# A change to a kernel

A Trainium2 kernel in raw Bass. Each change is traced through the code before it is run; then its result is given, and at the end why.

## The inputs

From the reference program:

~~~python
D_MODEL = 1024
BATCH = 1
SEQ = 256
DEPTH = 2
MLA_HEADS = 8
MLA_Q_RANK = 256
MLA_KV_RANK = 128
MLA_NOPE = 64
MLA_ROPE = 32
MLA_V = 64
ROPE_THETA = 10000.0
GDN_HEADS = 4
GDN_DK = 128
GDN_DV = 128
GDN_CONV = 4
GDN_CHUNK = 64
FOX_HEADS = 8
FOX_DH = 64
FOX_FORGET_BIAS_MEAN = 2.0
N_BRANCH = 3
BRANCH_W = 512
Q_BLOCK = 128
N_EXPERTS = 16
N_GROUPS = 4
TOP_K = 2
GROUP_SCORE_TOPK = 2
D_EXPERT = 512
DN_ALPHA = (2 * DEPTH) ** 0.25
DN_BETA = (8 * DEPTH) ** -0.25
EPS = 1e-6
GDN_QKV = GDN_HEADS * (2 * GDN_DK + GDN_DV)
FOX_QKV = 3 * FOX_HEADS * FOX_DH
IN_SPLITS = (MLA_Q_RANK, MLA_KV_RANK, MLA_ROPE,
             GDN_QKV, GDN_HEADS * GDN_DV, GDN_HEADS, GDN_HEADS,
             FOX_QKV, FOX_HEADS,
             N_BRANCH * D_MODEL)
D_IN = sum(IN_SPLITS)
kernel_name = "hybrid_mla_gdn_fox_grouped_moe_deepnorm"
~~~

The reference program's inputs, by name, type and shape:

~~~text
x: float32 [1, 256, 1024]
positions: int32 [1, 256]
w_in: float32 [2, 1024, 7088]
mla_q_norm: float32 [2, 256]
mla_w_uq: float32 [2, 256, 768]
mla_kv_norm: float32 [2, 128]
mla_w_ukv: float32 [2, 128, 1024]
gdn_conv: float32 [2, 4, 1536]
gdn_a_log: float32 [2, 4]
gdn_dt_bias: float32 [2, 4]
gdn_out_norm: float32 [2, 128]
fox_f_bias: float32 [2, 8]
w_branch: float32 [2, 3, 512, 1024]
w_out: float32 [2, 1024, 1024]
ln1_g: float32 [2, 1024]
ln1_b: float32 [2, 1024]
router_w: float32 [1024, 16]
router_bias: float32 [16]
exp_w_gate: float32 [2, 16, 1024, 512]
exp_w_up: float32 [2, 16, 1024, 512]
exp_w_down: float32 [2, 16, 512, 1024]
ln2_g: float32 [2, 1024]
ln2_b: float32 [2, 1024]
~~~

## The kernel

This version passes the check below. Parts that the changes do not touch are left out, as marked.

~~~python
from contextlib import ExitStack
import concourse.bass as bass
# ... lines 3 to 8 stand in the diff
AX = mybir.AxisListType
P = 128
D, T, L = 1024, 256, 2
TT = T // P
DK = D // P
Q_RANK, KV_RANK, ROPE, NOPE, HV = 256, 128, 32, 64, 64
H = 8
QH = NOPE + ROPE
FXH = 64 + 16
GH, GC = 4, 64
CONV = 4
E, F = 16, 512
CAP = 64
BW, NB = 512, 3
ALPHA = float((2 * L) ** 0.25)
EPS = 1e-6
MLA_SCALE, FOX_SCALE, GDN_SCALE = QH ** -0.5, 64 ** -0.5, 128 ** -0.5
D_IN = 7088
NEG = -1e30
W_COLS = 520
LOADS = [("in", 0, 416), ("in", 416, 512), ("in", 928, 512), ("in", 1440, 512), ("in", 1952, 520),
         ("in", 2472, 512), ("in", 2984, 512), ("in", 3496, 520), ("uq", 0, 768), ("ukv", 0, 1024)]
LOADS += [("in", 4016 + 512 * i, 512) for i in range(6)]
LOADS += [("branch", n, 1024) for n in range(NB)]
LOADS += [("out", 512 * i, 512) for i in range(2)]
NSLOT = 3
PRE = len(LOADS)
assert PRE % NSLOT == 0
# ... lines 37 to 42 stand in the diff
C_ROT = C_CAUS + 384
C_SLOT = C_ROT + 128
C_MISC = C_SLOT + P
C_END = C_MISC + 32
PR = 2 + 1 + 1 + CONV * 12
R_QN, R_KVN, R_ON, R_CONV = 0, 2, 3, 4
# ... lines 49 to 83 left out
def interleaved():
# ... lines 85 to 94 left out
    att = []
# ... lines 96 to 108 left out
    for i in range(n):
        for seq in (groups, att, gates):
            for step in seq[i * len(seq) // n:(i + 1) * len(seq) // n]:
                if seq is gates and int(step[0][4:]) >= 16 and f"yd_{LEVELS[-1]}_1" not in out:
                    late.append(step)
                else:
                    while late and seq is gates:
                        out += late.pop(0)
                    out += step
# ... lines 118 to 125 stand in the diff
NBANK = 8
FIXED = {"XG0": 0, "XT0": 3, "Y0": 4, "Y1": 5, "Y2": 6, "Y3": 7}
BANK_ORDER = FRONT + MIX + BACK
BANK, BEFORE = {}, [0] * NBANK
for _i, _name in enumerate(BANK_ORDER + list(FIXED)):
    _b = FIXED.get(_name, _i % NBANK)
    BANK[_name] = (_b, BEFORE[_b])
    BEFORE[_b] += 1
EXPERT = {"GU": (2, 0), "XG": (0, 0), "HG": (1, 0), "XT": (3, 0), "DN": (0, 1)}
PER_EXPERT = [2, 1, 1, 1]
AFTER = [BEFORE[b] + E * (PER_EXPERT[b] if b < 4 else 0) for b in range(NBANK)]
# ... lines 137 to 143 stand in the diff
route_mask slots_ready moe_zero g_made gw_made silu_gate dense_done_sp lnp_loaded""".split()
def build(nc, x, positions, w_in, w_uq, w_ukv, w_branch, w_out, w_gate, w_up, w_down, router_w,
          param_rows, row_params, ln_params, consts, out):
    ctx = ExitStack()
    with ctx:
        def sb(name, shape, dt=F32):
# ... lines 150 to 161 stand in the diff
        fq = sb("fq", [P, H, T])
        fk = sb("fk", [P, H, T])
# ... lines 164 to 180 stand in the diff
        rw = sb("rw", [P, DK, E])
# ... lines 182 to 188 stand in the diff
        def carve(a, b):
            lo = carved[0]
            carved[0] += a * b
            return gdn_mem[:, lo:lo + a * b].rearrange("p (a b) -> p a b", b=b)
        pre = carve(12, T + 4)
        cv = carve(12, T)
        gA, gR, DEC, EGC, CT = carve(16, P), carve(16, P), carve(8, P), carve(8, P), carve(8, P)
        def slot_mem(s, rows, n):
            flat = W[:, s, 0:rows * n] if s < NSLOT else gdn_mem[:, (s - NSLOT) * DK * F:(s - NSLOT) * DK * F + rows * n]
            return flat.rearrange("p (k n) -> p k n", n=n)
# ... lines 199 to 207 left out
        preflat = gdn_mem[:, 0:12 * (T + 4)]
        Y, X, T1 = [preflat[:, 1024 * i:1024 * i + 1024].rearrange("p (a b) -> p a b", b=P) for i in range(3)]
# ... lines 210 to 215 stand in the diff
        lnp = fk[:, :, :].rearrange("p (t a) c -> p t (a c)", t=TT)
        gflat = gate_lo[:, :, :].rearrange("p a b -> p (a b)")
        xg, xgT, hs, hh, hg, oe = [gflat[:, 512 * i:512 * i + 512] for i in range(6)]
        G = gflat[:, 3072:3072 + TT * CAP].rearrange("p (t c) -> p t c", t=TT)
# ... lines 220 to 237 left out
        def misc(i, lo=0, hi=P, n=1):
            return cst[lo:hi, C_MISC + i:C_MISC + i + n]
        bank = [ctx.enter_context(nc.psum_tensor(f"bank{i}", [P, 512], F32)) for i in range(NBANK)]
        filled = [sem(f"filled{i}") for i in range(NBANK)]
        drained = [sem(f"drained{i}") for i in range(NBANK)]
        ev = {name: sem(name) for name in EVENTS}
        act_chain, dve_chain = sem("act_chain"), sem("dve_chain")
        w_loaded = [sem(f"w_loaded{i}") for i in range(2 * NSLOT)]
        w_free = [sem(f"w_free{i}") for i in range(2 * NSLOT)]
        gdn_mem_free, gdn_mem_seen = sem("gdn_mem_free"), sem("gdn_mem_seen")
        consts_loaded, x_loaded = sem("consts_loaded"), sem("x_loaded")
# ... lines 249 to 260 stand in the diff
                pe.wait_ge(drained[b], k)
            return bank[b]
        def full(name):
            return filled[BANK[name][0]]
        def free(name):
            return drained[BANK[name][0]]
        def arrived(eng, name):
            b, k = BANK[name]
            eng.wait_ge(filled[b], k + 1)
            return bank[b]
        def landed(eng, name):
            b, k = BANK[name]
            eng.wait_ge(drained[b], k + 1)
# ... lines 274 to 300 left out
        def _(sp):
# ... lines 302 to 309 left out
            with sp.Fori(0, L) as l:
# ... lines 311 to 328 left out
                with sp.Fori(0, PAIRS) as i:
                    for odd in range(2):
                        for m, (wt, n) in enumerate(((w_gate, F), (w_up, F), (w_down, D))):
                            s = m if odd else m + NSLOT
                            src = wt[bass.ds(l * E + i * 2 + odd, 1), :, :].rearrange("e (k p) n -> p (e k) n", p=P)
# ... lines 334 to 338 left out
                with sp.If(overflow(sp, l)):
                    with sp.Fori(0, E) as e:
                        for s, (wt, n) in enumerate(((w_gate, F), (w_up, F), (w_down, D))):
                            src = wt[bass.ds(l * E + e, 1), :, :].rearrange("e (k p) n -> p (e k) n", p=P)
                            dst = W[:, s, 0:src.shape[1] * n].rearrange("p (k n) -> p k n", n=n)
# ... lines 344 to 352 left out
        def _(pe):
            def group(o, pairs, release=None):
                for i, (a, b) in enumerate(pairs):
                    mm = pe.matmul(o, a, b, start=i == 0, stop=i == len(pairs) - 1)
                    if i == 0 and release is not None:
                        mm.then_inc(w_free[release], 1)
                return mm
# ... lines 360 to 368 left out
            with pe.Fori(0, L) as l:
                def weights(j, n):
                    s = j % NSLOT
                    pe.wait_ge(w_loaded[s], l * (16 * USES) + 16 * (j // NSLOT + 1))
                    rows = {J_UQ: 2, J_UKV: 1}.get(j, 4 if J_BR <= j < J_OUT else DK)
                    return W[:, s, 0:rows * n].rearrange("p (k n) -> p k n", n=n)
                def turn_x(kind, first):
                    for i in range(4):
                        t, k0 = i // 2, 4 * (i % 2)
                        o = claim(pe, f"{kind}{i}")
                        for k in range(k0, k0 + 4):
                            mm = turn(o[:, (k - k0) * P:(k - k0 + 1) * P], x_tok[:, t, k * P:(k + 1) * P],
# ... lines 381 to 438 stand in the diff
                    o = claim(pe, f"mq{i}")
                    for c in range(2):
                        h = 2 * i + c
                        mm = group(o[0:QH, c * T:(c + 1) * T], [(w[:, k, h * QH:(h + 1) * QH], c_n[:, k, :]) for k in range(2)])
                    mm.then_inc(full(f"mq{i}"), 1)
                for i in range(4):
                    landed(pe, f"mq{i}")
                    o = claim(pe, f"mr{i}")
                    pe.matmul(o[0:QH, :], cst[0:QH, C_ROT:C_ROT + QH],
                              mq[0:QH, 2 * i:2 * i + 2, :].rearrange("p a b -> p (a b)"),
                              start=True, stop=True).then_inc(full(f"mr{i}"), 1)
# ... lines 450 to 453 left out
                for i in range(4):
# ... lines 455 to 459 left out
                    mm.then_inc(full(f"mk{i}"), 1)
                wv = w[:, 0, :].rearrange("p (h c) -> p h c", c=P)[:, :, NOPE:P]
                for t in range(TT):
                    o = claim(pe, f"mv{t}")
                    pe.matmul(o[:, :].rearrange("p (h c) -> p h c", c=HV), c_n[:, 2, t * P:(t + 1) * P], wv,
                              start=True, stop=True).then_inc(full(f"mv{t}"), 1)
                pe.wait_ge(ev["small_ready"], 1)
                o = claim(pe, "fF")
                lf = small[:, 5, :, :]
                pe.matmul(o[64:80, 0:P], lf[:, 0, :], tri, start=True, stop=True).then_inc(w_free[J_UKV % NSLOT], 1)
                group(o[64:80, P:T], [(lf[:, 0, :], ones), (lf[:, 1, :], tri)]).then_inc(full("fF"), 1)
                def step_pe(name):
                    o = claim(pe, name)
# ... lines 473 to 481 stand in the diff
                        if a < H:
                            pe.wait_ge(ev["mq_ready"], h // 2 + 1)
                            landed(pe, f"mk{h // 2}")
                            if a == 0:
                                pe.wait_ge(ev["kr_ready"], 1)
                            q, k = mq[0:QH, h, :], mk[0:QH, h, :]
# ... lines 488 to 524 left out
                    elif name.startswith("gcb") or name.startswith("gbt"):
                        t = int(name[3:])
                        src, by = (gB, tri_bd) if name.startswith("gcb") else (bB, ident)
# ... lines 528 to 573 left out
                    elif name.startswith("vn"):
# ... lines 575 to 582 left out
                        for h in range(GH):
                            p = 4 * t + h
                            dst = o[r:r + 64, h * P:(h + 1) * P]
# ... lines 586 to 588 left out
                    elif name.startswith("ot"):
# ... lines 590 to 596 left out
                        for h in range(GH):
                            p = 4 * t + h
                            dst = o[:, h * 64:(h + 1) * 64]
# ... lines 600 to 614 left out
                    mm.then_inc(full(name), 1)
                for name in MIX:
                    step_pe(name)
                for n in range(NB):
# ... lines 619 to 622 left out
                    else:
                        for a in range(H):
                            landed(pe, f"O{a + (H if n else 0)}")
                    for i in range(4):
# ... lines 627 to 633 stand in the diff
                for i in range(2):
                    w = weights(J_OUT + i, 512)
                    for t in range(TT):
                        o = claim(pe, f"wo{i}_{t}")
                        group(o[:, :], [(merged[:, k, t * P:(t + 1) * P], w[:, k, :]) for k in range(DK)],
                              (J_OUT + i - 1) % NSLOT if t == 0 else None).then_inc(full(f"wo{i}_{t}"), 1)
# ... lines 640 to 739 left out
                with pe.If(overflow(pe, l)):
                    pe.drain().then_inc(dense_free[0], 1)
                    pe.sem_inc(dense_free[1], 1)
                    with pe.Fori(0, E) as e:
# ... lines 744 to 750 left out
                        for t in range(TT):
                            for s, kind in enumerate("GU"):
                                w = weights_d(s, DK, F)
                                o = claim_d(f"{kind}{t}")
                                release = 2 if (kind, t) == ("G", 0) else 0 if (kind, t) == ("U", 1) else None
# ... lines 756 to 778 left out
        def halves(ap, n=2):
            return ap.rearrange("p (a b) -> p a b", a=n)
        @block.scalar
        def _(act):
            act.wait_ge(rope_in, 1)
            act.activation(rope_s[64:96, :], rtmp[64:96, 0, :], ACT.Sin).then_inc(rope_sin, 1)
            act.activation(rtmp[64:96, 1, :], rtmp[64:96, 0, :], ACT.Abs).then_inc(rope_chain, 1)
            act.wait_ge(rope_chain, 1)
            act.activation(rope_c[64:96, :], rtmp[64:96, 1, :], ACT.Sin, scale=-1.0, bias=misc(28, 64, 96)).then_inc(rope_sin, 1)
            with act.Fori(0, L) as l:
                count = [0]
                def link(ins):
                    count[0] += 1
                    ins.then_inc(act_chain, 1)
                    act.wait_ge(act_chain, count[0])
                def turned(kind, i):
# ... lines 795 to 826 stand in the diff
                act.preload_act_table_set("natural_log_exp_and_others")
                o = arrived(act, "crms")
                act.activation(c_rstd[:, 0, :], o[:, 0:T], ACT.Ln, scale=1.0 / Q_RANK, bias=eps)
                act.activation(c_rstd[:, 1, :], o[:, T:2 * T], ACT.Ln, scale=1.0 / KV_RANK, bias=eps).then_inc(free("crms"), 1)
                landed(act, "crms")
                act.activation(c_rstd[:, 0:2, :], c_rstd[:, 0:2, :], ACT.Exp, scale=-0.5).then_inc(ev["crstd_ready"], 1)
                act.wait_ge(ev["rows_ready"], 1)
                act.activation(rl[:, 0:4], rl[:, 0:4], ACT.Exp).then_inc(ev["gexp_ready"], 1)
                act.wait_ge(ev["small_neg"], 1)
                link(act.activation(small[:, 2, :, :], small[:, 1, :, :], ACT.Exp))
                act.activation(small[:, 3, :, :], small[:, 2, :, :], ACT.Ln, bias=ones[:, 0:1]).then_inc(ev["small_ln"], 1)
                act.wait_ge(ev["small_ready"], 1)
                act.activation(small[:, 4, :, 4:8], small[:, 4, :, 4:8], ACT.Exp).then_inc(ev["beta_ready"], 1)
# ... lines 840 to 848 left out
                for i in range(2):
                    act.activation(gsq[:, 4 * i:4 * i + 4, :], cv[:, 4 * i:4 * i + 4, :], ACT.Square).then_inc(ev["gsq_ready"], 1)
                def exps(a):
                    landed(act, f"S{a}")
                    for i, (lo, hi) in enumerate(((0, P), (P, P + T))):
                        ins = act.activation(sm[:, a % 4, lo:hi], sm[:, a % 4, lo:hi], ACT.Exp, scale=-1.0,
                                             bias=att[:, 0, 2 * a + i:2 * a + i + 1], accum_out=att[:, 1, 2 * a + i:2 * a + i + 1])
                    ins.then_inc(ev["p_exp"], 1)
                def step_act(name):
                    if name.startswith("gate"):
                        c = int(name[4:])
                        if c == 16:
                            arrived(act, f"yd_{LEVELS[-1]}_1")
# ... lines 862 to 867 stand in the diff
                    elif name.startswith("PT"):
                        a = int(name[2:])
                        if a == 2 * H - PT_LAG:
                            exps(2 * H - 1)
                        o = arrived(act, name)
                        act.activation(pt[:, a % 2, :], o[:, 0:384], ACT.Copy).then_inc(free(name), 1)
                    elif name.startswith("gn"):
                        i = int(name[2:])
                        o = arrived(act, name)
                        act.activation(grstd[:, 2 * i:2 * i + 2, :], halves(o[:, :]), ACT.Ln, bias=eps).then_inc(free(name), 1)
                        landed(act, name)
                        if i < 2:
                            ins = act.activation(grstd[:, 2 * i:2 * i + 2, :], grstd[:, 2 * i:2 * i + 2, :], ACT.Exp,
                                                 scale=-0.5, bias=misc(30))
                        else:
                            ins = act.activation(grstd[:, 2 * i:2 * i + 2, :], grstd[:, 2 * i:2 * i + 2, :], ACT.Exp, scale=-0.5)
# ... lines 884 to 893 left out
                    elif name.startswith("tx") or name.startswith("t1_"):
                        t = int(name[-1])
                        o = arrived(act, name)
                        dst = (X if name.startswith("tx") else T1)[:, 4 * t:4 * t + 4, :]
                        act.activation(dst, halves(o[:, :], 4), ACT.Copy).then_inc(free(name), 1)
                    elif name.startswith("wt"):
                        t = int(name[2:])
                        o = arrived(act, name)
                        act.activation(WT[:, 4 * t:4 * t + 4, :], halves(o[:, :], 4), ACT.Copy, scale=-1.0).then_inc(free(name), 1)
                    elif name.startswith("vn"):
                        r = 64 * (int(name[2:]) % 2)
                        o = arrived(act, name)
                        act.activation(vn[r:r + 64, :], o[r:r + 64, :], ACT.Copy).then_inc(free(name), 1)
                    elif name.startswith("gr"):
                        i = int(name[2:])
# ... lines 909 to 915 stand in the diff
                                       bias=eps).then_inc(free(name), 1)
                        landed(act, name)
                        act.activation(DEC[:, 4 * i:4 * i + 4, :], DEC[:, 4 * i:4 * i + 4, :], ACT.Exp,
                                       scale=-0.5).then_inc(ev["orstd_ready"], 1)
                def row_exp(t):
                    act.wait_ge(ev["decay_diff"], t + 1)
                    o = arrived(act, f"gcb{t}")
                    act.activation(EGC[:, 4 * t:4 * t + 4, :], halves(o[:, :], 4), ACT.Exp).then_inc(free(f"gcb{t}"), 1)
# ... lines 924 to 980 left out
        def _(dve):
# ... lines 982 to 1006 left out
            with dve.Fori(0, L) as l:
                count = [0]
                def link(ins):
                    count[0] += 1
                    ins.then_inc(dve_chain, 1)
                    dve.wait_ge(dve_chain, count[0])
                dve.tensor_copy(pc[:, :], pcols_all[:, bass.ds(l * PR, PR)])
                link(dve.tensor_copy(rl[:, :], rowb[:, bass.ds(l * 16, 16)]))
                dve.sem_inc(ev["rows_ready"], 1)
                def turned(kind, i):
# ... lines 1017 to 1043 stand in the diff
                landed(dve, "gab")
                landed(dve, "ff")
                dve.scalar_tensor_tensor(small[:, 1, :, :], small[:, 0, :, :], -1.0, small[:, 0, :, :],
                                         ALU.mult, ALU.min).then_inc(ev["small_neg"], 1)
                dve.wait_ge(ev["crstd_ready"], 1)
                landed(dve, "cq")
                landed(dve, "ckv")
                for i in range(3):
                    dve.scalar_tensor_tensor(c_n[:, i, :], c_raw[:, i, :], pc[:, i:i + 1], c_rstd[:, i // 2, :],
                                             ALU.mult, ALU.mult).then_inc(ev["cn_ready"], 1)
                dve.wait_ge(ev["small_ln"], 1)
# ... lines 1055 to 1061 left out
                def spread(dst, cols, done):
                    dve.tensor_copy(dst.rearrange("p (t h) c -> p t h c", t=TT),
                                    small[:, 4, :, cols:cols + 4].unsqueeze(3).broadcast_to([P, TT, 4, P])).then_inc(ev[done], 1)
# ... lines 1065 to 1067 left out
                for i in range(4):
                    o = arrived(dve, f"mr{i}")
                    q = mq[64:96, 2 * i:2 * i + 2, :]
                    dve.tensor_tensor(rtmp[64:96, :, :], halves(o[64:96, :]), both(rope_s), ALU.mult).then_inc(free(f"mr{i}"), 1)
                    link(dve.tensor_tensor(q, q, both(rope_c), ALU.mult))
                    dve.tensor_tensor(q, q, rtmp[64:96, :, :], ALU.add).then_inc(ev["mq_ready"], 1)
                    dve.wait_ge(ev["mq_ready"], i + 1)
                o = arrived(dve, "mkr")
                dve.tensor_tensor(rtmp[64:96, 0, :], o[64:96, 0:T], rope_s[64:96, :], ALU.mult).then_inc(free("mkr"), 1)
                link(dve.tensor_tensor(kr[64:96, 1, :], kr[64:96, 0, :], rope_c[64:96, :], ALU.mult))
                dve.tensor_tensor(kr[64:96, 1, :], kr[64:96, 1, :], rtmp[64:96, 0, :], ALU.add).then_inc(ev["kr_turned"], 1)
                o = arrived(dve, "fF")
                dve.tensor_scalar(fe[64:80, 0, :], o[64:80, 0:T], misc(2, 64, 80), misc(3, 64, 80), ALU.mult, ALU.add)
                dve.tensor_scalar(fe[64:80, 1, :], o[64:80, 0:T], misc(3, 64, 80), misc(2, 64, 80), ALU.mult, ALU.add)\
                   .then_inc(free("fF"), 1)
                def rows4(ap):
                    return ap.unsqueeze(2).broadcast_to([P, 4, P])
                def masks4(ap, n=8):
                    return ap.unsqueeze(1).broadcast_to([P, n, P])
                def probabilities(a):
                    dve.wait_ge(ev["p_exp"], a + 1)
                    link(dve.reciprocal(att[:, 2, 2 * a:2 * a + 2], att[:, 1, 2 * a:2 * a + 2]))
                    for i, (lo, hi) in enumerate(((0, P), (P, P + T))):
                        ins = dve.tensor_scalar(sm[:, a % 4, lo:hi], sm[:, a % 4, lo:hi],
# ... lines 1092 to 1098 stand in the diff
                        o = arrived(dve, name)
                        scale = MLA_SCALE if a < H else 1.0
                        for i, (lo, hi) in enumerate(((0, P), (P, P + T))):
                            ins = dve.tensor_tensor_reduce(sm[:, a % 4, lo:hi], o[:, lo:hi],
                                                           causal[:, 0:P] if i == 0 else causal[:, P:P + T],
                                                           -scale, 3e38, ALU.add, ALU.min, att[:, 0, 2 * a + i:2 * a + i + 1])
                        ins.then_inc(free(name), 1)
                        if a >= 2:
                            probabilities(a - 2)
                    elif name.startswith("PT"):
                        a = int(name[2:]) + PT_LAG + 1
                        if a - 2 in (2 * H - 2, 2 * H - 1):
                            probabilities(a - 2)
                    elif name[0] == "O":
# ... lines 1113 to 1119 stand in the diff
                        q = cv[:, 2 * i:2 * i + 2, :]
                        dve.tensor_tensor(q, q, grstd[:, 2 * i:2 * i + 2, :], ALU.mult).then_inc(ev["qk_ready"], 1)
                        if i == 3:
# ... lines 1123 to 1125 left out
                    elif name == "gcc":
# ... lines 1127 to 1129 left out
                        dve.tensor_tensor(tex[:, 0, :, :], gcc[:, :, 4:8], gcc[:, :, 0:4], ALU.subtract).then_inc(ev["tok_diff"], 1)
# ... lines 1131 to 1162 left out
                    elif name == "tk1" or name == "tv1":
                        arrived(dve, name)
                        for t in range(TT):
                            o = arrived(dve, f"{name[:2]}{t}")
                            if name == "tk1":
                                dve.tensor_tensor(RK[:, 4 * t:4 * t + 4, :], halves(o[:, :], 4), rows4(tex[:, 3, t, :]), ALU.mult)
                                ins = dve.tensor_tensor(KD[:, 4 * t:4 * t + 4, :], halves(o[:, :], 4), rows4(tex[:, 2, t, :]), ALU.mult)
                            else:
                                ins = dve.tensor_tensor(RV[:, 4 * t:4 * t + 4, :], halves(o[:, :], 4),
                                                        rows4(small[:, 4, t, 4:8]), ALU.mult)
                            ins.then_inc(free(f"{name[:2]}{t}"), 1)
                    elif name[:3] in ("xd_", "yd_"):
                        t = int(name[-1])
                        dst = (X if name[0] == "x" else Y)[:, 4 * t:4 * t + 4, :]
                        o = arrived(dve, name)
                        if name.startswith("xd_2_"):
                            landed(dve, f"tx{t}")
                        dve.tensor_tensor(dst, dst, halves(o[:, :], 4), ALU.subtract).then_inc(free(name), 1)
# ... lines 1181 to 1187 stand in the diff
                            last = EGC[:, 4 * t:4 * t + 4, r + 63]
                            link(dve.tensor_tensor(state[:, :, :], state[:, :, :], rows4(last), ALU.mult))
                    elif name.startswith("su"):
                        o = arrived(dve, name)
                        if name == "su0":
                            dve.tensor_copy(state[:, :, :], halves(o[:, :], 4)).then_inc(free(name), 1)
# ... lines 1194 to 1200 stand in the diff
                            link(dve.scalar_tensor_tensor(part, part, pc[:, R_ON:R_ON + 1],
                                                          DEC[:, 4 * i:4 * i + 4, :].rearrange("p a b -> p (a b)"), ALU.mult, ALU.mult))
                            dve.tensor_tensor(part, part, zs[:, 2 * i:2 * i + 2, :].rearrange("p a b -> p (a b)"), ALU.mult)\
# ... lines 1204 to 1206 left out
                for n in range(NB):
                    for i in range(4):
# ... lines 1209 to 1214 left out
                        else:
# ... lines 1216 to 1218 left out
                            ins = dve.tensor_tensor(m, m, halves(brtmp[:, i % 2, :]), ALU.add)
# ... lines 1220 to 1405 left out
~~~

## The check

Each version is built for the chip and then run in the instruction-level simulator with its race detector on. The run must end, and the outputs must be finite and agree with the reference within bounds. A version can fail by a data race, a semaphore race, a deadlock, NaN or inf, wrong values, a read of memory that it has not written, or a refusal by the build. The simulator fills memory that was never written with NaN and refuses most reads of bytes that still belong to an earlier tile.

## Change 1, to the kernel above

~~~diff
--- before.py
+++ after.py
@@ -3,6 +3,7 @@
 import numpy as np
 from concourse import mybir
 F32 = mybir.dt.float32
+F32R = mybir.dt.float32r
 I32 = mybir.dt.int32
 ALU = mybir.AluOpType
 ACT = mybir.ActivationFunctionType
@@ -37,6 +38,21 @@
 PAIRS = E // 2
 USES = PRE // NSLOT + PAIRS
 J_UQ, J_UKV, J_GATE, J_BR, J_OUT = 8, 9, 10, 16, 19
+N_FRONT = 8
+PIECES = []
+for _j in list(range(N_FRONT)) + list(range(J_GATE, J_BR)):
+    _n = LOADS[_j][2]
+    PIECES += [(_j, c, P) for c in range(0, _n - _n % P, P)]
+    PIECES += [(_j, _n - _n % P, _n % P)] if _n % P else []
+PIECE = {(j, c): i for i, (j, c, n) in enumerate(PIECES)}
+def hi_place(i):
+    j, c, n = PIECES[i]
+    if j < N_FRONT:
+        return ("front", c // P) if n == P else ("small", 1)
+    return "small", c // P % 2
+HI_BEFORE = {}
+for _i in range(len(PIECES)):
+    HI_BEFORE[_i] = max((k for k in range(_i) if hi_place(k) == hi_place(_i)), default=None)
 C_ID, C_TRIBD, C_ONES, C_ONESBD, C_TRI, C_LVL = 0, 128, 256, 384, 512, 640
 LEVELS = (1, 2, 4, 8, 16, 32)
 C_CAUS = C_LVL + 128 * len(LEVELS)
@@ -118,8 +134,8 @@
     assert not late
     return out
 MIX = interleaved()
-FRONT = [f"xa{i}" for i in range(4)] + ["cq", "ckv"] + [f"gp{i}" for i in range(6)] + ["gz0", "gz1", "gab"] + \
-    ["fq0", "fq1", "fk0", "fk1", "fv0", "fv1", "ff", "crms"] + [f"mq{i}" for i in range(4)] + \
+FRONT = [f"xa{i}" for i in range(4)] + ["cq", "ckv"] + [f"gp{i}" for i in range(6)] + ["gz0", "gz1", "abT"] + \
+    ["fq0", "gab", "fq1", "fk0", "fk1", "fv0", "fv1", "fT", "crms", "ff"] + [f"mq{i}" for i in range(4)] + \
     [f"mr{i}" for i in range(4)] + ["mkr"] + [f"mk{i}" for i in range(4)] + ["mv0", "mv1", "fF"]
 BACK = [f"br{n}_{j}" for n in range(NB) for j in range(4)] + [f"wo{h}_{t}" for h in range(2) for t in range(TT)] + \
     [f"xb{i}" for i in range(4)] + ["rt", "rp"]
@@ -137,7 +153,7 @@
 DENSE = {"G0": (0, 0), "U0": (1, 0), "G1": (2, 0), "U1": (3, 0), "HT0": (4, 0), "HT1": (5, 0),
          "D0_0": (6, 0), "D0_1": (7, 0), "D1_0": (6, 1), "D1_1": (7, 1)}
 PER_DENSE = [1, 1, 1, 1, 1, 1, 2, 2]
-EVENTS = """rows_ready pad_zero conv_ready silu_ready crstd_ready cn_ready small_neg small_ln gexp_ready small_ready
+EVENTS = """xh_ready hi_made lo_made hi_used rows_ready pad_zero conv_ready silu_ready crstd_ready cn_ready small_neg small_ln gexp_ready small_ready
 beta_ready fext_ready mq_ready kr_turned kr_ready gsq_ready grstd_ready qk_ready gb_ready bb_ready
 tok_diff tok_exp decay_diff decay_min decay_exp decay_ready  qd_ready y_first ct_ready
 osq_ready orstd_ready og_ready p_exp p_ready gates_sig merged_ready ln_in ln_sum ln_negmean ln_sq ln_rstd x_normed
@@ -150,12 +166,17 @@
             return ctx.enter_context(nc.sbuf_tensor(name, shape, dt))
         def sem(name):
             return ctx.enter_context(nc.semaphore(name))
-        W = sb("W", [P, NSLOT, DK * W_COLS])
+        with nc.sbuf_tensor("W", [P, NSLOT, DK * W_COLS], F32) as W, nc.sbuf_tensor("xT", [P, DK, T], F32) as xT, \
+                nc.sbuf_tensor("gate_lo", [P, 16, T], F32) as gate_lo:
+            pass
+        W_lo = sb("W_lo", [P, NSLOT, DK * W_COLS], F32R)
+        xh = sb("xh", [P, DK, T], F32R)
+        hi_front = sb("hi_front", [P, DK, 4 * P], F32R)
         cst = sb("cst", [P, C_END])
         x_tok = sb("x_tok", [P, TT, D])
-        xT = sb("xT", [P, DK, T])
-        gate_lo = sb("gate_lo", [P, 16, T])
-        oT = sb("oT", [P, NB, 4, T])
+        xl = sb("xl", [P, DK, T], F32R)
+        w_hi = sb("w_hi", [P, 2, DK, P], F32R)
+        o_mla = sb("o_mla", [P, 4, T])
         mq = sb("mq", [P, H, T])
         mk = sb("mk", [P, H, T])
         mv = sb("mv", [P, TT, 512])
@@ -164,17 +185,13 @@
         fv = sb("fv", [P, TT, 512])
         kr = sb("kr", [P, 2, T])
         rtmp = sb("rtmp", [P, 2, T])
-        fe = sb("fe", [P, 2, T])
         rope_c = sb("rope_c", [P, T])
         rope_s = sb("rope_s", [P, T])
         zs = sb("zs", [P, 4, T])
         gdn_mem = sb("gdn_mem", [P, 12 * (T + 4) + 12 * T + 7 * 1024])
-        vn = sb("vn", [P, 512])
-        state = sb("state", [P, 4, P])
         sm = sb("sm", [P, 4, 384])
         pt = sb("pt", [P, 2, 384])
         pcols_all = sb("pcols_all", [P, L * PR])
-        prow = sb("prow", [P, P])
         pc = sb("pc", [P, PR])
         rowb = sb("rowb", [P, L * 16 + E])
         rl = sb("rl", [P, 16])
@@ -182,7 +199,7 @@
         small = sb("small", [P, 6, TT, 16])
         gcc = sb("gcc", [P, TT, 8])
         tex = sb("tex", [P, 4, TT, 4])
-        att = sb("att", [P, 4, 32])
+        att = sb("att", [P, 3, 32])
         lnst = sb("lnst", [P, 8])
         over_flag = sb("over_flag", [P, 1], I32)
         carved = [0]
@@ -210,6 +227,12 @@
         gate_hi = preflat[:, 1024:3072].rearrange("p (a b) -> p a b", b=T)
         KD = cv[:, 4:8, :].rearrange("p a (b c) -> p (a b) c", c=P)
         RV = cv[:, 8:12, :].rearrange("p a (b c) -> p (a b) c", c=P)
+        fe = rtmp
+        prow = sm[:, 0, 0:P]
+        abT, fT = sm[0:8, 0, 0:T], sm[0:8, 1, 0:T]
+        vn = mq[:, 0:2, :].rearrange("p a b -> p (a b)")
+        state = mq[:, 2:4, :].rearrange("p a (b c) -> p (a b) c", c=P)
+        oT = [o_mla, mk[:, 4:8, :], mv[:, :, :].rearrange("p t (a c) -> p (t a) c", c=T)]
         merged = mq
         brtmp = mk[:, 0:4, :].rearrange("p (a b) c -> p a (b c)", b=2)
         res = fq[:, :, :].rearrange("p (t a) c -> p t (a c)", t=TT)
@@ -249,12 +272,21 @@
         rows_turned, pcols_ready = sem("rows_turned"), sem("pcols_ready")
         rope_chain, rope_in, rope_sin, rope_ready = sem("rope_chain"), sem("rope_in"), sem("rope_sin"), sem("rope_ready")
         dve_start = sem("dve_start")
+        load_seen = sem("load_seen")
         over_known, over_seen = sem("over_known"), sem("over_seen")
         dense_loaded = [sem(f"dense_loaded{i}") for i in range(NSLOT)]
         dense_free = [sem(f"dense_free{i}") for i in range(NSLOT)]
         layer_done, layer_seen, layer_go, stored = sem("layer_done"), sem("layer_seen"), sem("layer_go"), sem("stored")
-        def view(name):
-            return bank[BANK[name][0]]
+        def hi_half(i):
+            kind, b = hi_place(i)
+            n = PIECES[i][2]
+            return hi_front[:, :, b * P:b * P + n] if kind == "front" else w_hi[:, b, :, 0:n]
+        def piece_of_w(i):
+            j, c, n = PIECES[i]
+            return slot_mem(j % NSLOT, DK, LOADS[j][2])[:, :, c:c + n]
+        def lo_half(i, cols=None):
+            j, c, n = PIECES[i]
+            return W_lo[:, j % NSLOT, 0:DK * LOADS[j][2]].rearrange("p (k n) -> p k n", k=DK)[:, :, c:c + (cols or n)]
         def claim(pe, name):
             b, k = BANK[name]
             if k:
@@ -381,58 +413,74 @@
                                       first if i == 0 and k == 0 else None)
                         mm.then_inc(full(f"{kind}{i}"), 1)
                 turn_x("xa", 2)
-                for i in range(4):
-                    landed(pe, f"xa{i}")
-                def project(o, w, c, m, release=None):
-                    return group(o, [(w[:, k, c:c + m], xT[:, k, :]) for k in range(DK)], release)
-                def project_tok(o, w, c, n, t, release=None):
-                    return group(o, [(xT[:, k, t * P:(t + 1) * P], w[:, k, c:c + n]) for k in range(DK)], release)
-                w = weights(0, 416)
-                o = claim(pe, "cq")
-                project(o[:, 0:T], w, 0, P)
-                project(o[:, T:2 * T], w, P, P).then_inc(full("cq"), 1)
+                pe.wait_ge(ev["xh_ready"], 4)
+                def product(o, i, release=None):
+                    hi, lo = hi_half(i), lo_half(i)
+                    pe.wait_ge(ev["hi_made"], i + 1)
+                    for k in range(DK):
+                        mm = pe.matmul(o, hi[:, k, :], xh[:, k, :], start=k == 0, stop=False)
+                        if k == 0 and release is not None:
+                            mm.then_inc(w_free[release], 1)
+                    if i == 0:
+                        for b in range(4):
+                            landed(pe, f"xa{b}")
+                    for k in range(DK):
+                        mm = pe.matmul(o, hi[:, k, :], xl[:, k, :], start=False, stop=False)
+                    mm.then_inc(ev["hi_used"], 1)
+                    pe.wait_ge(ev["lo_made"], i + 1)
+                    for k in range(DK):
+                        mm = pe.matmul(o, lo[:, k, :], xh[:, k, :], start=False, stop=k == DK - 1)
+                    return mm
+                def pair(name, i, release=None):
+                    o = claim(pe, name)
+                    product(o[:, 0:T], i, release)
+                    product(o[:, T:2 * T], i + 1).then_inc(full(name), 1)
+                pair("cq", 0)
                 o = claim(pe, "ckv")
-                project(o[:, 0:T], w, 2 * P, P)
-                project(o[64:96, T:2 * T], w, 3 * P, ROPE).then_inc(full("ckv"), 1)
+                product(o[:, 0:T], 2)
+                product(o[0:ROPE, T:2 * T], 3).then_inc(full("ckv"), 1)
                 for i in range(6):
                     j = 1 + i // 2
-                    w = weights(j, 512)
-                    o = claim(pe, f"gp{i}")
-                    for c in range(2):
-                        mm = project(o[:, c * T:(c + 1) * T], w, ((2 * i + c) % 4) * P, P,
-                                     (j - 1) % NSLOT if i % 2 == 0 and c == 0 else None)
-                    mm.then_inc(full(f"gp{i}"), 1)
-                w = weights(4, 520)
+                    pair(f"gp{i}", PIECE[j, 2 * P * (i % 2)], (j - 1) % NSLOT if i % 2 == 0 else None)
                 for i in range(2):
-                    o = claim(pe, f"gz{i}")
-                    for c in range(2):
-                        mm = project(o[:, c * T:(c + 1) * T], w, (2 * i + c) * P, P, 3 % NSLOT if i == c == 0 else None)
-                    mm.then_inc(full(f"gz{i}"), 1)
-                o = claim(pe, "gab")
-                for t in range(TT):
-                    mm = project_tok(o[:, 8 * t:8 * t + 8], w, 512, 8, t)
-                mm.then_inc(full("gab"), 1)
-                for j, kind in ((5, "fq"), (6, "fk")):
-                    w = weights(j, 512)
-                    for i in range(2):
-                        o = claim(pe, f"{kind}{i}")
-                        for c in range(2):
-                            mm = project(o[:, c * T:(c + 1) * T], w, (2 * i + c) * P, P,
-                                         (j - 1) % NSLOT if i == c == 0 else None)
-                        mm.then_inc(full(f"{kind}{i}"), 1)
-                w = weights(7, 520)
+                    pair(f"gz{i}", PIECE[4, 2 * P * i], 3 % NSLOT if i == 0 else None)
+                o = claim(pe, "abT")
+                product(o[0:8, 0:T], PIECE[4, 512]).then_inc(full("abT"), 1)
+                def turn_small(name, src, turned_from):
+                    landed(pe, turned_from)
+                    o = claim(pe, name)
+                    for t in range(TT):
+                        mm = pe.transpose(o[:, 8 * t:8 * t + 8], src[:, t * P:(t + 1) * P], cst[0:8, C_ID:C_ID + 8])
+                    mm.then_inc(full(name), 1)
+                pair("fq0", PIECE[5, 0], 4 % NSLOT)
+                turn_small("gab", abT, "abT")
+                pair("fq1", PIECE[5, 2 * P])
+                for i in range(2):
+                    pair(f"fk{i}", PIECE[6, 2 * P * i], 5 % NSLOT if i == 0 else None)
+                first = PIECE[7, 0]
+                whi, wlo = hi_front, lo_half(first, 512)
+                pe.wait_ge(ev["lo_made"], first + 4)
                 for t in range(TT):
                     o = claim(pe, f"fv{t}")
-                    project_tok(o[:, :], w, 0, 512, t, 6 % NSLOT if t == 0 else None).then_inc(full(f"fv{t}"), 1)
-                o = claim(pe, "ff")
-                for t in range(TT):
-                    mm = project_tok(o[:, 8 * t:8 * t + 8], w, 512, 8, t)
-                mm.then_inc(full("ff"), 1)
+                    tok = slice(t * P, (t + 1) * P)
+                    for k in range(DK):
+                        mm = pe.matmul(o[:, :], xh[:, k, tok], whi[:, k, :], start=k == 0, stop=False)
+                        if t == k == 0:
+                            mm.then_inc(w_free[6 % NSLOT], 1)
+                        mm = pe.matmul(o[:, :], xl[:, k, tok], whi[:, k, :], start=False, stop=False)
+                    if t == 1:
+                        mm.then_inc(ev["hi_used"], 4)
+                    for k in range(DK):
+                        mm = pe.matmul(o[:, :], xh[:, k, tok], wlo[:, k, :], start=False, stop=k == DK - 1)
+                    mm.then_inc(full(f"fv{t}"), 1)
+                o = claim(pe, "fT")
+                product(o[0:8, 0:T], PIECE[7, 512]).then_inc(full("fT"), 1)
                 landed(pe, "cq")
                 landed(pe, "ckv")
                 o = claim(pe, "crms")
                 group(o[:, 0:T], [(ones, c_sq[:, 0, :]), (ones, c_sq[:, 1, :])], 7 % NSLOT)
                 group(o[:, T:2 * T], [(ones, c_sq[:, 2, :])]).then_inc(full("crms"), 1)
+                turn_small("ff", fT, "fT")
                 w = weights(J_UQ, 768)
                 pe.wait_ge(ev["cn_ready"], 3)
                 for i in range(4):
@@ -473,9 +521,7 @@
                     if name.startswith("gate"):
                         c = int(name[4:])
                         j = J_GATE + c // 4
-                        w = weights(j, 512)
-                        mm = project(o[:, 0:T], w, (c % 4) * P, P,
-                                     (j - 1) % NSLOT if c % 4 == 0 and c > 0 else None)
+                        mm = product(o[:, 0:T], PIECE[j, (c % 4) * P], (j - 1) % NSLOT if c % 4 == 0 and c > 0 else None)
                     elif name[0] == "S" and name[1:].isdigit():
                         a = int(name[1:])
                         h = a % H
@@ -627,7 +673,7 @@
                         o = claim(pe, f"br{n}_{i}")
                         for c in range(2):
                             m = 2 * i + c
-                            mm = group(o[:, c * T:(c + 1) * T], [(w[:, k, m * P:(m + 1) * P], oT[:, n, k, :]) for k in range(4)],
+                            mm = group(o[:, c * T:(c + 1) * T], [(w[:, k, m * P:(m + 1) * P], oT[n][:, k, :]) for k in range(4)],
                                        (j - 1) % NSLOT if m == 0 else None)
                         mm.then_inc(full(f"br{n}_{i}"), 1)
                 pe.wait_ge(ev["merged_ready"], 4)
@@ -795,32 +841,59 @@
                     t, k0 = i // 2, 4 * (i % 2)
                     o = arrived(act, f"{kind}{i}")
                     act.activation(xT[:, k0:k0 + 4, t * P:(t + 1) * P], halves(o[:, :], 4), ACT.Copy).then_inc(free(f"{kind}{i}"), 1)
-                turned("xa", 0)
-                turned("xa", 2)
+                def make_hi(*pieces):
+                    for i in pieces:
+                        j, c, n = PIECES[i]
+                        if c == 0:
+                            act.wait_ge(w_loaded[j % NSLOT], l * (16 * USES) + 16 * (j // NSLOT + 1))
+                            act.sem_inc(load_seen, 1)
+                        if HI_BEFORE[i] is not None:
+                            act.wait_ge(ev["hi_used"], HI_BEFORE[i] + 1)
+                        act.activation(hi_half(i), piece_of_w(i), ACT.Copy).then_inc(ev["hi_made"], 1)
+                make_hi(0)
+                for i in range(4):
+                    t, k0 = i // 2, 4 * (i % 2)
+                    o = arrived(act, f"xa{i}")
+                    act.activation(xh[:, k0:k0 + 4, t * P:(t + 1) * P], halves(o[:, :], 4), ACT.Copy)\
+                       .then_inc(ev["xh_ready"], 1)
+                make_hi(1, 2, 3)
                 o = arrived(act, "cq")
                 act.activation(c_raw[:, 0:2, :], halves(o[:, :]), ACT.Copy)
                 act.activation(c_sq[:, 0:2, :], halves(o[:, :]), ACT.Square).then_inc(free("cq"), 1)
+                make_hi(PIECE[1, 0], PIECE[1, P])
                 o = arrived(act, "ckv")
                 act.activation(c_raw[:, 2, :], o[:, 0:T], ACT.Copy)
-                act.activation(kr[64:96, 0, :], o[64:96, T:2 * T], ACT.Copy)
+                act.activation(kr[64:96, 0, :], o[0:ROPE, T:2 * T], ACT.Copy)
                 act.activation(c_sq[:, 2, :], o[:, 0:T], ACT.Square).then_inc(free("ckv"), 1)
+                make_hi(PIECE[1, 2 * P], PIECE[1, 3 * P])
                 act.wait_ge(ev["pad_zero"], 1)
                 for i in range(6):
                     o = arrived(act, f"gp{i}")
                     act.activation(pre[:, 2 * i:2 * i + 2, 3:3 + T], halves(o[:, :]), ACT.Copy).then_inc(free(f"gp{i}"), 1)
+                    first = PIECE[2 + i // 2, 2 * P * (i % 2)]
+                    make_hi(first, first + 1)
+                make_hi(PIECE[4, 512])
                 for i in range(2):
                     o = arrived(act, f"gz{i}")
                     act.activation(zs[:, 2 * i:2 * i + 2, :], halves(o[:, :]), ACT.Silu).then_inc(free(f"gz{i}"), 1)
-                for kind, dst, scale in (("fq", fq, FOX_SCALE), ("fk", fk, 1.0)):
+                    make_hi(PIECE[5, 2 * P * i], PIECE[5, 2 * P * i + P])
+                o = arrived(act, "abT")
+                act.activation(abT, o[0:8, 0:T], ACT.Copy).then_inc(free("abT"), 1)
+                for kind, dst, scale, j in (("fq", fq, FOX_SCALE, 6), ("fk", fk, 1.0, 7)):
                     for i in range(2):
                         o = arrived(act, f"{kind}{i}")
                         for r in range(2):
                             ins = act.activation(dst[0:64, 4 * i + r:4 * i + r + 3:2, :], halves(o[64 * r:64 * r + 64, :]),
                                                  ACT.Copy, scale=scale)
                         ins.then_inc(free(f"{kind}{i}"), 1)
+                        make_hi(PIECE[j, 2 * P * i], PIECE[j, 2 * P * i + P])
+                make_hi(PIECE[7, 512], PIECE[J_GATE, 0])
                 for t in range(TT):
                     o = arrived(act, f"fv{t}")
                     act.activation(fv[:, t, :], o[:, :], ACT.Copy).then_inc(free(f"fv{t}"), 1)
+                o = arrived(act, "fT")
+                act.activation(fT, o[0:8, 0:T], ACT.Copy).then_inc(free("fT"), 1)
+                make_hi(PIECE[J_GATE, P])
                 for i in range(3):
                     act.wait_ge(ev["conv_ready"], i + 1)
                     act.activation(cv[:, 4 * i:4 * i + 4, :], cv[:, 4 * i:4 * i + 4, :], ACT.Silu).then_inc(ev["silu_ready"], 1)
@@ -862,6 +935,8 @@
                             landed(act, f"xd_{LEVELS[-2]}_1")
                         o = arrived(act, name)
                         act.activation(gate_tile(c), o[:, 0:T], ACT.Copy).then_inc(free(name), 1)
+                        if c + 2 < 24:
+                            make_hi(PIECE[J_GATE, 0] + c + 2)
                     elif name[0] == "S" and name[1:].isdigit():
                         if int(name[1:]) > 0:
                             exps(int(name[1:]) - 1)
@@ -909,7 +984,7 @@
                         if i == 0:
                             landed(act, "ot3")
                             landed(act, "su2")
-                            act.activation(EGC[:, :, :].rearrange("p (a b) c -> p a (b c)", b=2), oT[:, 1, :, :],
+                            act.activation(EGC[:, :, :].rearrange("p (a b) c -> p a (b c)", b=2), oT[1],
                                            ACT.Square).then_inc(ev["osq_ready"], 1)
                         o = arrived(act, name)
                         act.activation(DEC[:, 4 * i:4 * i + 4, :], halves(o[:, :], 4), ACT.Ln, scale=1.0 / P,
@@ -1017,27 +1092,42 @@
                     t, k0 = i // 2, 4 * (i % 2)
                     o = arrived(dve, f"{kind}{i}")
                     dve.tensor_copy(xT[:, k0:k0 + 4, t * P:(t + 1) * P], halves(o[:, :], 4)).then_inc(free(f"{kind}{i}"), 1)
-                turned("xa", 1)
-                turned("xa", 3)
-                def conv(i):
-                    landed(dve, f"gp{2 * i}")
-                    landed(dve, f"gp{2 * i + 1}")
+                for i in range(4):
+                    t, k0 = i // 2, 4 * (i % 2)
+                    dve.wait_ge(ev["xh_ready"], i + 1)
+                    o = arrived(dve, f"xa{i}")
+                    part = (slice(None), slice(k0, k0 + 4), slice(t * P, (t + 1) * P))
+                    dve.tensor_tensor(xl[part], halves(o[:, :], 4), xh[part].bitcast(F32), ALU.subtract).then_inc(free(f"xa{i}"), 1)
+                def make_lo(*pieces):
+                    for i in pieces:
+                        dve.wait_ge(ev["hi_made"], i + 1)
+                        dve.tensor_tensor(lo_half(i), piece_of_w(i), hi_half(i).bitcast(F32), ALU.subtract).then_inc(ev["lo_made"], 1)
+                def conv(i, j):
+                    if j == 0:
+                        landed(dve, f"gp{2 * i}")
+                        landed(dve, f"gp{2 * i + 1}")
+                    for c in range(4 * i, 4 * i + 4):
+                        tap = pc[:, R_CONV + 12 * j + c:R_CONV + 12 * j + c + 1]
+                        if j == 0:
+                            ins = dve.tensor_scalar(cv[:, c, :], pre[:, c, 0:T], tap, None, ALU.mult)
+                        else:
+                            ins = dve.scalar_tensor_tensor(cv[:, c, :], pre[:, c, j:j + T], tap, cv[:, c, :], ALU.mult, ALU.add)
+                    if j < CONV - 1:
+                        link(ins)
+                    else:
+                        ins.then_inc(ev["conv_ready"], 1)
+                make_lo(*range(PIECE[3, 0]))
+                for i in range(3):
                     for j in range(CONV):
-                        for c in range(4 * i, 4 * i + 4):
-                            tap = pc[:, R_CONV + 12 * j + c:R_CONV + 12 * j + c + 1]
-                            if j == 0:
-                                ins = dve.tensor_scalar(cv[:, c, :], pre[:, c, 0:T], tap, None, ALU.mult)
-                            else:
-                                ins = dve.scalar_tensor_tensor(cv[:, c, :], pre[:, c, j:j + T], tap, cv[:, c, :], ALU.mult, ALU.add)
-                        if j < CONV - 1:
-                            link(ins)
-                    ins.then_inc(ev["conv_ready"], 1)
-                for i in range(3):
-                    conv(i)
+                        make_lo(PIECE[3 + i, j * P])
+                        conv(i, j)
+                    if i == 1:
+                        make_lo(PIECE[4, 512])
                 o = arrived(dve, "gab")[:, 0:16].rearrange("p (t c) -> p t c", t=TT)
                 dve.scalar_tensor_tensor(small[:, 0, :, 0:4], o[:, :, 0:4], -1.0,
                                          rl[:, 4:8].unsqueeze(1).broadcast_to([P, TT, 4]), ALU.mult, ALU.subtract)
                 dve.tensor_copy(small[:, 0, :, 4:8], o[:, :, 4:8]).then_inc(free("gab"), 1)
+                make_lo(*range(PIECE[6, 0], PIECE[J_GATE, P]))
                 o = arrived(dve, "ff")[:, 0:16].rearrange("p (t c) -> p t c", t=TT)
                 dve.tensor_tensor(small[:, 0, :, 8:16], o, rl[:, 8:16].unsqueeze(1).broadcast_to([P, TT, 8]),
                                   ALU.add).then_inc(free("ff"), 1)
@@ -1092,7 +1182,10 @@
                                                 att[:, 2, 2 * a + i:2 * a + i + 1], None, ALU.mult)
                     ins.then_inc(ev["p_ready"], 1)
                 def step_dve(name):
-                    if name[0] == "S" and name[1:].isdigit():
+                    if name.startswith("gate"):
+                        if int(name[4:]) < 23:
+                            make_lo(PIECE[J_GATE, 0] + int(name[4:]) + 1)
+                    elif name[0] == "S" and name[1:].isdigit():
                         a = int(name[1:])
                         if a >= 4:
                             arrived(dve, f"PT{a - 4}")
@@ -1113,7 +1206,7 @@
                         a = int(name[1:])
                         h, r = a % H, 64 * (a % 2)
                         o = arrived(dve, name)
-                        dve.tensor_copy(oT[r:r + 64, 0 if a < H else 2, h // 2, :], o[r:r + 64, 0:T]).then_inc(free(name), 1)
+                        dve.tensor_copy(oT[0 if a < H else 2][r:r + 64, h // 2, :], o[r:r + 64, 0:T]).then_inc(free(name), 1)
                     elif name.startswith("gn"):
                         i = int(name[2:])
                         dve.wait_ge(ev["grstd_ready"], i + 1)
@@ -1181,7 +1274,7 @@
                     elif name.startswith("ot"):
                         n = int(name[2:])
                         o = arrived(dve, name)
-                        dve.tensor_copy(oT[:, 1, :, n * GC:(n + 1) * GC], o[:, 0:GH * GC].rearrange("p (h c) -> p h c", c=GC))\
+                        dve.tensor_copy(oT[1][:, :, n * GC:(n + 1) * GC], o[:, 0:GH * GC].rearrange("p (h c) -> p h c", c=GC))\
                            .then_inc(free(name), 1)
                         if 0 < n < 3:
                             t, r = n // 2, 64 * (n % 2)
@@ -1194,7 +1287,7 @@
                         else:
                             dve.tensor_tensor(state[:, :, :], state[:, :, :], halves(o[:, :], 4), ALU.add).then_inc(free(name), 1)
                     elif name == "gr1":
-                        og = oT[:, 1, :, :].rearrange("p h c -> p (h c)")
+                        og = oT[1].rearrange("p h c -> p (h c)")
                         for i in range(2):
                             dve.wait_ge(ev["orstd_ready"], i + 1)
                             part = og[:, 512 * i:512 * i + 512]
~~~

### Trace

1. Hunks in order.
- `F32R` alias; `PIECES`, `PIECE`, `hi_place`, `HI_BEFORE`.
- `FRONT` gains `abT`, `fT`; `gab` and `ff` move.
- Events `xh_ready hi_made lo_made hi_used`.
- `W`, `xT`, `gate_lo` are allocated in a `with` that closes at once; `W_lo`, `xh`, `hi_front`, `xl`, `w_hi` (float32r) and `o_mla` follow; `oT` goes.
- `fe`, `vn`, `state`, `prow` lose their tensors; `att` shrinks to 3 rows.
- Aliases: `fe = rtmp`; `prow`, `abT`, `fT` in `sm`; `vn`, `state` in `mq`; `oT` = `o_mla`, `mk[:, 4:8]`, `mv`.
- Semaphore `load_seen`; `hi_half`, `piece_of_w`, `lo_half`; `view` removed.
- PE: three-pass `product`, `pair`, `turn_small`, new `fv`; gates; `oT[n]`.
- ACT: `make_hi`, `xh` copies, `abT`/`fT` copies, `kr` source, `oT[1]`.
- DVE: `xl`, `make_lo`, `conv(i, j)`, `oT` writes.

2. Pieces. j0: 0-3 (3 is 32 wide, small 1). j1: 4-7, j2: 8-11, j3: 12-15, j4: 16-20 (20 small 1), j5: 21-24, j6: 25-28, j7: 29-33 (33 small 1), gates: 34-57, alternating small 0/1. `HI_BEFORE`: 4→0, 7→None, 20→3, 29..32→25..28, 33→20, 34→None, 35→33, 36→34.

3. Do the counts match the index? ACT makes 0, 1-3, 4-7, 8-19 in the `gp` loop (`2 + i // 2` runs to j4), 20, 21-24, 25-32, 33, 34, 35, then `c + 2` up to 57. DVE makes 0-11, 12-15, 16-19, 20, 21-24, 25-34 (`PIECE[J_GATE, P]` = 35), then 35-57. PE runs 0-28, adds 4 for `fv` (33), then 33 and the gates. All three counts ascend with the index.

4. Deadlock in the front? `make_hi(4, 5)` needs `hi_used` 2, met in `cq`. `make_hi(8, 9)` needs 6, met by `gp0`, which ACT has already awaited. DVE `conv(0, 0)` needs `gp1` drained, which ACT does after pieces 6-7. `conv(1, 0)` follows lo 16 and needs `gp3`. `conv(2, 0)` follows lo 21; hi 21 needs `gz0` (lo 16, 17, done). `gab` needs `abT` drained, which ACT does after `make_hi(23, 24)`, needing `hi_used` 20; met. PE's `fk0` needs lo 25, which DVE makes after `gab`. `ff` follows `crms`, and ACT drains `fT` before it awaits `crms`. No cycle appears. The gate order in `MIX` is left out.

5. Memory names. `W_lo`, `xh`, `hi_front` have the byte sizes of `W` (49,920), `xT` (8,192) and `gate_lo` (16,384) and follow their release in the same order, so they evidently occupy the same bytes. `make_lo` then overwrites `W` in place. The full space total cannot be formed, since `c_raw`, `grstd` and others are in omitted lines. Added: `xl` 8,192, `w_hi` 8,192, `o_mla` 4,096 = 20,480 bytes. Removed: `oT` 12,288, `fe`, `vn`, `state` 6,144, `prow` 512, `att` 128 = 19,072. The growth is 1,408 bytes.

6. In-place `make_lo`: is a later read of `W` hurt? `make_hi(i)` reads piece i's columns, and `make_lo(i)` waits `hi_made` i+1 before writing those columns. Other pieces are disjoint columns. Does piece 1's read through `W` meet bytes now written as `W_lo`? No: it reads columns 128-255 of each k row, and lo 0 wrote only 0-127. Each reload writes under `W` before `W` is read again. Slot release: `gp0`'s first matmul frees slot 0 after PE's lo 3 matmuls, which waited on `lo_made` 4, so ACT and DVE are finished there. The Trainium skill, PSUM, states that matmuls complete in program order.

7. `hi_front` against `gate_lo`. Gate 0's ACT copy waits for a PE product issued after all `fv` matmuls, and DVE's lo 29-32 precede `fv` through `lo_made` 33. Next layer, `make_hi(0)` is now ACT's first act and writes over `gate_lo`, where the expert tiles live. It waits only `w_loaded[0]`; SP's issue of that load is in omitted lines.

8. Is `hi` overwritten while DVE still reads it? `make_hi(4)` waits `hi_used` 1. That increment sits on the last `hi·xl` matmul of piece 0, and `pe.wait_ge(ev["lo_made"], i + 1)` comes after it. So `hi_used` 1 says nothing of `make_lo(0)`, which reads `hi_half(0)`. Another path is needed. ACT awaits `cq` before `make_hi(4, 5)`, and `cq` fills after lo 0 and lo 1. `make_hi(6)` follows `ckv` (lo 2). Pieces 8-19 follow `gp i`, which consumed the same places. Piece 20 replaces 3, covered by `ckv`. 21-24 follow `gz0`/`gz1` (16-19), 25-28 follow `fq`, 29-32 follow `fk`. 33 replaces 20, covered by `abT`; 35 follows `fT`; gate c+2 follows gate c. Every case is closed by an `arrived`.

9. `abT`/`fT` in `sm`. PE transposes wait on `landed(pe, turned_from)`. `sm[:, 0]` is rewritten by DVE at S0, after DVE's `arrived` on `gab` and `ff`. `prow` is used at start-up, in omitted lines.

10. `fe = rtmp`. On DVE, the `kr` add reads `rtmp[64:96, 0, :]` and increments `kr_turned`. Next comes `arrived(dve, "fF")`, then the write to `fe[64:80, 0, :]`, the same bytes. Is the read ordered before the write? `fF` waits on `small_ready` and on `claim`: `fF` is 41 in `FRONT` order (4+2+6+3+10+4+4+1+4+2 = 40 names before it, index 40, bank 0); index 32 is `mr3`, whose drain precedes the `kr` lines. The `mk` waits are omitted, and PE awaits `kr_ready` only at S0. Nothing printed waits on `kr_turned` before the write. The Trainium skill, VectorE, warns about same-engine read-after-write and calls the queue in-order; on a write after a read it does not say. The earlier write to `rtmp[64:96, 0]` at `mkr` is preceded by `dve.wait_ge(ev["mq_ready"], i + 1)`, which also orders it behind the last read. The new pair has no such wait, so it is a candidate race.

11. `vn`, `state` over `mq`. The `S` steps 0-7 read `mq` on PE. ACT's `vn` write follows a later PE fill only if `MIX` puts `vn0` after S1, and `su0` after S3; omitted. `oT[1]` over `mk[4:8]` needs `ot0` after S7. `oT[2]` over `mv` is written at O8 onward, after PE's O7; its layout moves 4×256 columns, all MLA `O` matmuls being earlier. `merged = mq` is written after the branches.

12. Operands. ACT's copy from PSUM partitions 0-31 to `kr[64:96]` resembles the printed `fq` shift in kind but is quadrant-aligned, with one input. The float32r matmuls write from partition 0 with `start` once per group; the two groups per bank are sequential, so the second `start` clears bits only of a finished group. `load_seen` is incremented 14 times a layer, and no hunk waits on or clears it. ACT's `sem_inc` follows the `w_loaded` wait and serves to fix it.

13. Weighing. Counts, banks and the hi/lo protocol close. The riskiest new access is the `fe` write over `rtmp` in step 10, met on every schedule, one engine, with no printed wait. The `mq`/`mk` aliases rest on omitted order, and a float32r refusal is unsupported by the printed lines. The forecast is a data race, with a pass close behind if in-order execution on DVE counts as ordering.

Verdict before the run: it fails with a data race (chance of passing: 42 in 100).

### Result

The version failed with a data race.

~~~text
RaceCondition: Single-core race (core 0)
WRITE(rtmp) without proper synchronization with prior op READ(rtmp) which is DVE instruction #126, but this WRITE is only synchronized with DVE instructions through #125.
Prior Instruction I-3902 : DVE TensorTensor wait:S[dve_chain]>=16 out=[dt.float32@kr_set+33024:[[512, 32], [1, 256]]] in=[dt.float32@kr_set+33024:[[512, 32], [1, 256]], dt.float32@rtmp_set+32768:[[512, 32], [1, 256]]] op=AluOpType.add  update:S[kr_turned]++1
Current Instruction I-3904 : DVE TensorScalarPtr wait:S[filled0]>=6 out=[dt.float32@rtmp_set+32768:[[512, 16], [1, 256]]] in=[dt.float32@bank0_set+32768:[[512, 16], [1, 256]], dt.float32@cst_set+135170:[[2080, 16], [1, 1]], dt.float32@cst_set+135171:[[2080, 16], [1, 1]]] op0=AluOpType.mult reverse0=False op1=AluOpType.add reverse1=False apply_transpose=False is_tensor_scalar_addr=False is_scalar_tensor_tensor=False is_tensor_tensor_scan=False negate_second_output=False 
~~~

## Trying a fix

Step 10 found it: I-3902, DVE #126, is the `kr` add reading `rtmp`; I-3904 is the first `fe` write, synchronized only through #125. The change's `fe = rtmp` set it off. DVE must wait for the add's `kr_turned`, which keeps the alias. The `fe` row 1 write is already covered by `mq_ready` 4.

~~~diff
--- before.py
+++ after.py
@@ -1168,4 +1168,5 @@
                 dve.tensor_tensor(kr[64:96, 1, :], kr[64:96, 1, :], rtmp[64:96, 0, :], ALU.add).then_inc(ev["kr_turned"], 1)
                 o = arrived(dve, "fF")
+                dve.wait_ge(ev["kr_turned"], 1)
                 dve.tensor_scalar(fe[64:80, 0, :], o[64:80, 0:T], misc(2, 64, 80), misc(3, 64, 80), ALU.mult, ALU.add)
                 dve.tensor_scalar(fe[64:80, 1, :], o[64:80, 0:T], misc(3, 64, 80), misc(2, 64, 80), ALU.mult, ALU.add)\
~~~

The add increments `kr_turned` on completion, so the wait puts its read of `rtmp` before the `fe` write. The awaited instruction is earlier on the same queue and needs nothing later, so no deadlock arises; no count or space changes. What remains is a second fault hidden behind this one: `vn` and `state` over `mq`, `oT[1]` over `mk`, or `hi_front` over `gate_lo` in the next layer, all resting on left-out order. A pass is likelier than not. Chance of passing: 72 in 100.

The patched version passed the check.

The pass confirms that the missing order was the fault and that no second one shows in the check; the patched version was not run on a chip. The patch cures it: the `fe` write now starts only after the `kr` add completes, while every hunk of the change stays. That `kr_turned` is back at 0 at the start of each layer, so that a wait for 1 holds in both, rests on left-out lines. A separate `fe` tensor would also remove the overlap, at 2,048 bytes per partition, but the printed allocations leave no room for it.

## Why change 1 failed

Before the change, `fe = sb("fe", [P, 2, T])` had bytes of its own, which protected these unchanged lines. The deciding rule comes from the message: in the check, a write after a read needs a wait or an explicit drain to order it even when both run on DVE. The added wait counts the completion increment of the read itself, so it orders the pair.

Whether the pair does harm on a chip is unclear (not run).

The trace in hindsight. Step 10 decided it, and its index and bank for `fF` agree with the message. It credits the in-order queue to the wrong page: the Trainium skill states it under "DVE: scalar operands, raw-bit mode, write accounting and state across instructions". The message settles the doubt of step 13: program order on DVE does not count as ordering for the checker. It also shows that the omitted `mk` waits give no path. Steps 7, 9 (`prow`) and 11 rested on left-out lines; the shared bytes in step 5 and the purpose of `load_seen` in step 12 were inferred. The patched version keeps those aliases, `load_seen` and the float32r operands, so they raise no fault in the simulator; it was not run on a chip.

To carry over. When a change aliases one SBUF buffer onto another, find the last accesses under the old name and the first write under the new one, and check that waits or an explicit drain order the write after each of them, a wait being on its own increment or on one ordered after it, also when both run on the same engine.
